# A change to a kernel

A Trainium2 kernel in raw Bass. Each change is traced through the code before it is run; then its result is given, and at the end why.

## The inputs

From the reference program:

~~~python
D_MODEL = 1024
BATCH = 1
SEQ = 512
DEPTH = 2
HEAD_DIM = 64
N_HEADS = D_MODEL // HEAD_DIM
N_SB_HEADS = N_HEADS // 2
N_DIL_HEADS = N_HEADS - N_SB_HEADS
N_FOX_HEADS = N_HEADS
D_ATTN = N_HEADS * HEAD_DIM
D_FF = -(-8 * D_MODEL // (3 * 256)) * 256
ROPE_THETA = 500000.0
ROT_DIM = HEAD_DIM // 4
Q_BLOCK = 128
DIL_PATTERNS = ((128, 1), (512, 4), (2048, 16))
RMS_EPS = 1e-5
N_EVEN = (DEPTH + 1) // 2
N_ODD = DEPTH // 2
kernel_name = "hybrid_stickbreak_dilated_fox_trunk"
_drawn_inputs = setup_inputs
def setup_inputs(seed: int = 0) -> dict:
    key = jax.random.key(seed)
    ks = jax.random.split(key, 12)
    f32 = jnp.float32
    res_scale = (2.0 * DEPTH) ** -0.5
    x = jax.random.normal(ks[0], (BATCH, SEQ, D_MODEL), f32)
    norm_mix = 1.0 + 0.02 * jax.random.normal(ks[1], (DEPTH, D_MODEL), f32)
    w_qkv_even = jax.random.normal(ks[2], (N_EVEN, D_MODEL, 3 * D_ATTN), f32) * D_MODEL ** -0.5
    w_o_even = jax.random.normal(ks[3], (N_EVEN, D_ATTN, D_MODEL), f32) * (D_ATTN ** -0.5 * res_scale)
    w_qkvf_odd = jax.random.normal(ks[4], (N_ODD, D_MODEL, 3 * D_ATTN + N_FOX_HEADS), f32) * D_MODEL ** -0.5
    b_forget = jax.random.uniform(ks[5], (N_ODD, N_FOX_HEADS), f32, minval=1.0, maxval=4.0)
    w_o_odd = jax.random.normal(ks[6], (N_ODD, D_ATTN, D_MODEL), f32) * (D_ATTN ** -0.5 * res_scale)
    norm_ffn = 1.0 + 0.02 * jax.random.normal(ks[7], (DEPTH, D_MODEL), f32)
    w_ffn_in = jax.random.normal(ks[8], (DEPTH, D_MODEL, 2 * D_FF), f32) * D_MODEL ** -0.5
    w_ffn_out = jax.random.normal(ks[9], (DEPTH, D_FF, D_MODEL), f32) * (D_FF ** -0.5 * res_scale)
    norm_final = 1.0 + 0.02 * jax.random.normal(ks[10], (D_MODEL,), f32)
    return {"x": x, "norm_mix": norm_mix, "w_qkv_even": w_qkv_even, "w_o_even": w_o_even,
            "w_qkvf_odd": w_qkvf_odd, "b_forget": b_forget, "w_o_odd": w_o_odd,
            "norm_ffn": norm_ffn, "w_ffn_in": w_ffn_in, "w_ffn_out": w_ffn_out,
            "norm_final": norm_final}
def setup_inputs(seed=0):
    import zlib
    import numpy as np
    out = dict(_drawn_inputs(seed))
    spreads = {}
    factors = {'norm_mix': 6.966, 'norm_ffn': 4.958, 'norm_final': 2.922}
    for name, (base, spread) in spreads.items():
        noise = np.random.default_rng([zlib.crc32(name.encode()), seed]).standard_normal(out[name].shape)
        drawn = base * np.exp(spread * noise) if base else spread * noise
        out[name] = __import__('jax').numpy.asarray(drawn.astype(out[name].dtype))
    for name, factor in factors.items():
        out[name] = (out[name] * factor).astype(out[name].dtype)
    return out
~~~

## The kernel

This version passes the check below. Parts that the changes do not touch are left out, as marked.

~~~python
from contextlib import ExitStack
import numpy as np
import concourse.bass as bass
from concourse import mybir
F32 = mybir.dt.float32
F32R = mybir.dt.float32r
BF16 = mybir.dt.bfloat16
ALU = mybir.AluOpType
ACT = mybir.ActivationFunctionType
AX = mybir.AxisListType.X
P = 128
D, T, DH, DFF, DEPTH = 1024, 512, 64, 2816, 2
NB = D // P
NT = T // P
NF = DFF // P
NPAIR = D // (2 * DH)
HEADS = 2 * NPAIR
STICK = NPAIR // 2
SCALE = DH ** -0.5
EPS = 1e-5
THETA = 500000.0
ROT = DH // 4
CONSTS = 7
MASKED = -1e30
POOL_OUT = 2
JOB = 8 * P
KW = [T - b * P for b in range(NT)]
KO = [sum(KW[:b]) for b in range(NT)]
# ... lines 29 to 31 left out
PACK = {4 * P: (0, 0), 3 * P: (1, 0), P: (1, 3 * P), 2 * P: (2, 0)}
KR, QR = (2, 3, 1, 0), (1, 0, 2, 3)
SIGNALS, DONE, PASSED = 3, (1, 2, 2, 3), (1, 3, 3, 4)
JV, JQK, JO, JIN, NOUT = 8, 2 * NPAIR, NB, 2 * NF, 3
# ... lines 36 to 40 left out
def loop(eng, start, end, body):
    if end - start == 1:
        body(start)
    elif end > start:
        with eng.Fori(start, end) as i:
            body(i)
def blk(i):
    return bass.ds(i, 1)
def trunk(nc, xt_d, gains_d, wa0_d, wa1_d, wf_d, win_d, wout_d, bf_d, rope_d, mult_d, masks_d, out_d):
    ctx = ExitStack()
    with ctx:
# ... lines 52 to 55 left out
        def sem(name):
            return ctx.enter_context(nc.semaphore(name))
# ... lines 58 to 68 left out
            assert used[0] <= NF * T
            return f_hi[:, a:a + n], f_lo[:, a:a + n]
        o_hi, o_lo = (v.rearrange("p (c t) -> p c t", c=NB) for v in parts(NB * T))
        pt = [parts(TRI) for _ in range(2)]
# ... lines 73 to 78 stand in the diff
        tmp = sb("tmp", [P, T])
        tmp2 = sb("tmp2", [P, T])
        tmp3 = sb("tmp3", [P, T])
        col_tmp = sb("col_tmp", [P, NT])
# ... lines 83 to 95 left out
        bforget = sb("bforget", [HEADS, 1])
# ... lines 97 to 100 left out
        f_rows = nc.dram_tensor("f_rows", (2, 4, HEADS, T), F32).ap()
        masks32 = v32[:, 0, :]
        zb = [[bank(f"zb{e}{b}") for b in range(3)] for e in range(2)]
        pb = bank("pb")
        ob = bank("ob")
        sums, col_sums = ob, zb[1][2]
# ... lines 107 to 111 left out
        def zt(e, w):
            b, at = PACK[w]
            return zb[e][b][:, at:at + w]
        x_loaded = [sem(f"x_loaded{i}") for i in range(4)]
        gains_loaded, const_loaded, const_ready, ones_ready = (sem(n) for n in ("gains_loaded", "const_loaded", "const_ready", "ones_ready"))
        w_loaded = [sem("w_loaded0"), sem("w_loaded1")]
        w_hi_ready, w_lo_ready, job_done = sem("w_hi_ready"), sem("w_lo_ready"), sem("job_done")
        h_hi_ready, h_lo_ready, x_new = sem("h_hi_ready"), sem("h_lo_ready"), sem("x_new")
        sq_ready, ssq_ready, ssq_summed, ln_done, rms_ready = (sem(n) for n in ("sq_ready", "ssq_ready", "ssq_summed", "ln_done", "rms_ready"))
        v_ready = sem("v_ready")
        qk_scaled, qk_hi_ready, qk_lo_ready, qk_dup_ready = (sem(n) for n in ("qk_scaled", "qk_hi_ready", "qk_lo_ready", "qk_dup_ready"))
        vs_hi_ready, vs_ready = sem("vs_hi_ready"), sem("vs_ready")
        z_ready, abs_ready, exp_done, ln_ready = (sem(n) for n in ("z_ready", "abs_ready", "exp_done", "ln_ready"))
        sp_ready, sp_hi_ready, sp_lo_ready = sem("sp_ready"), sem("sp_hi_ready"), sem("sp_lo_ready")
# ... lines 126 to 131 stand in the diff
        fg_step, fg_act, rows_stored, rows_loaded = (sem(n) for n in ("fg_step", "fg_act", "rows_stored", "rows_loaded"))
        eps_ready, col_ready, rms_raw, newton = sem("eps_ready"), sem("col_ready"), sem("rms_raw"), sem("newton")
        rows_clear, pool_out_ready = sem("rows_clear"), sem("pool_out_ready")
        rope_shuffled, rope_sin, mv2_clear = sem("rope_shuffled"), sem("rope_sin"), sem("mv2_clear")
# ... lines 136 to 141 stand in the diff
        def gate_cols(w):
            return w[:, g_job % 2, :].rearrange("p (c n) -> p c n", c=NB)[:, :, 0:HEADS]
        tmp_r = [v[0:HEADS, :] for v in (sp_hi[:, 0:T], sp_hi[:, T:2 * T], sp_lo[:, 0:T], sp_lo[:, T:2 * T], pt[1][0][:, 0:T])]
        block = ctx.enter_context(nc.Block())
# ... lines 146 to 150 left out
            return JOB0[L] + JATT[L]
        def ffn_out_job(L):
            return ffn_job(L) + JIN
        def own(e):
# ... lines 155 to 160 stand in the diff
            def tiles(i):
                e = i // 2
                return e, (tmp, tmp2)[i % 2], (st if is_st(kind, i) else mv)[e]
            if f_hi_part:
                for i in which:
                    e, t, to = tiles(i)
                    eng.wait_ge(qk_scaled, jn * 2 + (L * HEADS + 1 + i % 2))
                    if not isinstance(jn, int) or jn > 0:
                        eng.wait_ge(z_ready, jn * (2 * SIGNALS) + (L * HEADS + e - 1) * SIGNALS)
                    f_hi_part(to[own(e), :], t[own(e), :]).then_inc(qk_hi_ready, 1)
            if f_lo_part:
                for i in which:
                    e, t, hi = tiles(i)
                    eng.wait_ge(qk_hi_ready, jn * 4 + (4 * L * NPAIR + i + 1))
                    out = st[e][other(e), :] if is_st(kind, i) else mv2[e][own(e), :]
                    f_lo_part(out, t[own(e), :], hi[own(e), :].bitcast(F32)).then_inc(qk_lo_ready, 1)
            if f_dup:
                for i in which:
                    e, t, hi = tiles(i)
                    if not is_st(kind, i) or kind == "fox":
                        eng.wait_ge(qk_hi_ready, jn * 4 + (4 * L * NPAIR + i + 1))
                        out = st2[e][own(e), :] if is_st(kind, i) else mv[e][other(e), :]
                        f_dup(out, hi[own(e), :].bitcast(F32)).then_inc(qk_dup_ready, 1)
        @block.sync
        def _(sp):
            def load(n0, di, half, src, width=JOB):
# ... lines 187 to 190 left out
                sp.dma_start(w_raw[:, s, 0:width], src).then_inc(w_loaded[s], 16)
            def loads(n0, count, dram, first):
                def two(i):
                    for e in range(2):
                        load(n0 + e, i * 2, i, dram[blk(i * 2 + (first + e))].rearrange("o p n -> p (o n)"))
                loop(sp, 0, count // 2, two)
# ... lines 197 to 206 left out
            def f_load(j):
                for e in range(2):
                    for ab, rows in enumerate((st2[e], mv2[e])):
                        sp.dma_start(rows[DH * (1 - e):DH * (1 - e) + 4, :].bitcast(F32),
                                     f_rows[ab][:, blk(j * 2 + e), :].rearrange("r o t -> r (o t)")).then_inc(rows_loaded, 16)
            for L in range(DEPTH):
# ... lines 213 to 216 left out
                else:
# ... lines 218 to 223 left out
                    one, hi, lo, nhi, nlo = (tmp_r[i] for i in range(5))
                    for ab, rows in enumerate(((one, one, hi, lo), (nhi, nlo, one, one))):
                        for r, src in enumerate(rows):
                            sp.dma_start(f_rows[ab, r], src.bitcast(F32)).then_inc(rows_stored, 16)
# ... lines 228 to 233 left out
                    def pair(j):
                        for e in range(2):
                            r = JV + 5 + e
                            load(n + 1 + r, j * 2, j, wa[blk(j * 2 + r)].rearrange("o p n -> p (o n)"))
                        sp.wait_ge(z_ready, j * (2 * SIGNALS) + (HEADS + 2) * SIGNALS)
                        f_load(j + 1)
                    loop(sp, 0, NPAIR - 1, pair)
# ... lines 241 to 252 left out
            for m in (0, 1, 2, NB - 2, 3, 4, 5, NB - 1):
# ... lines 254 to 257 left out
                sp.dma_start(out_d[:, m, :], v32[:].rearrange("p a b -> p (a b)")[:, m * T:(m + 1) * T]).then_inc(out_stored, 16)
            sp.wait_ge(out_stored, 16 * NB)
        @block.tensor
        def _(pe):
            mm = nc.tensor.matmul
# ... lines 263 to 265 left out
            def product(out, s, chunks, hi, lo, start=True, stop=True, wait=None, at=0, ends=True):
                for c, k in enumerate(chunks, at):
# ... lines 268 to 270 left out
                    mm(out, wh, hi[:, k, :], start=start and c == at, stop=False)
                    mm(out, wh, lo[:, k, :], start=False, stop=False)
                    last = mm(out, wl, hi[:, k, :], start=False, stop=stop and c == at + len(chunks) - 1)
                if ends:
                    last.then_inc(job_done, 1)
# ... lines 276 to 280 left out
            def sum_squares(stage, cols):
                pe.wait_ge(ssq_ready, (stage + 1) * NB)
                last = mm(sums[:], ones[:], ssq[:], start=True, stop=True)
                if cols:
                    for t in range(NT):
                        last = mm(col_sums[:, t:t + 1], ssq[:, t * P:(t + 1) * P], ones[:, 0:1], start=True, stop=True)
                last.then_inc(ssq_summed, 1)
# ... lines 288 to 293 left out
            def scores(kind, S, e):
                order = list(range(NT) if kind != "stick" else reversed(range(NT)))
                for b in order:
                    at, w, move = ((slice(b * P, (b + 1) * P), KW[b], slice(b * P, T)) if kind == "stick" else
                                   (slice(b * P, (b + 1) * P), QW[b], slice(0, QW[b])))
                    out = zt(e, w)
                    mm(out, st[e][:, at], mv[e][:, move], start=w != 3 * P, stop=False, skip_group_check=True)
                    mm(out, (st2 if kind == "fox" else st)[e][:, at], mv2[e][:, move], start=False, stop=False,
                       skip_group_check=True)
                for n, b in enumerate(order):
                    w = KW[b] if kind == "stick" else QW[b]
                    mask, at = ((m_strict[:], slice(0, P)) if kind == "stick" else
                                (m_dil[:, T - w:T], slice(0, w)) if kind == "dil" else (m_causal[:], slice(w - P, w)))
                    last = mm(zt(e, w)[:, at], ident_b[:], mask, start=False, stop=True, skip_group_check=True)
                    if n:
                        last.then_inc(z_ready, 1)
            def suffix_sums(S, e):
                pe.wait_ge(sp_hi_ready, S * NT + NT)
                pe.wait_ge(sp_lo_ready, S * NT + NT)
                for b in reversed(range(NT)):
                    out = zt(e, KW[b])
                    for later in range(b + 1, NT):
                        for v in (sp_hi, sp_lo):
                            mm(out[:, (later - b) * P:KW[b]], neg_one, v[:, KO[later]:KO[later] + KW[later]],
                               start=False, stop=False, skip_group_check=True)
                    for v in (sp_hi, sp_lo):
                        last = mm(out, neg_tri, v[:, KO[b]:KO[b] + KW[b]],
                                  start=False, stop=v is sp_lo, skip_group_check=True)
                    if b < NT - 1:
                        last.then_inc(second_ready, 1)
            def transposes(S, e):
                pe.wait_ge(rows_ready, (S - 2 * STICK) * NT + NT)
                for b in range(NT):
                    for k in reversed(range(b + 1)):
                        last = nc.tensor.transpose(zt(e, KW[k])[:, (b - k) * P:(b - k + 1) * P],
                                                   s32[e][:, QO[b] + k * P:QO[b] + (k + 1) * P], ident[:])
                        if b == NT - 1 and k in (2, 0):
                            last.then_inc(second_ready, 2 - k // 2)
            def second(kind, S, e):
                (suffix_sums if kind == "stick" else transposes)(S, e)
            def values(S, kind, e):
                hi, lo = pt[e]
                for n, b in enumerate(KR):
                    X = S if kind == "stick" else S - 2 * STICK
# ... lines 338 to 351 stand in the diff
                        at=blocks[0], ends=blocks[-1] == NB - 1)
            def pair(L, kind, j, before=None, projects=2, first=False, fill=(), ropes=False):
                for e in range(2):
                    S = j * 2 + (L * HEADS + e)
                    pe.wait_ge(qk_lo_ready, j * 4 + (4 * L * NPAIR + 2 * e + 2))
                    pe.wait_ge(qk_dup_ready, j * 4 + (2 * NPAIR + 2 * e + 2) if kind == "fox" else j * 2 + (e + 1))
                    if e == 0 and kind == "fox":
                        pe.wait_ge(rows_loaded, j * 64 + 64)
                    if not first:
                        read(before, S - 2)
                    scores(kind, S, e)
                    if not (first and e == 0):
                        second(before if e == 0 else kind, S - 1, 1 - e)
                    if e < projects:
# ... lines 366 to 369 left out
                        else:
                            pe.wait_ge(qk_scaled, j * 2 + (L * HEADS + 3 + e))
                        product(pb[:], n0 % 2, range(NB), h_hi, h_lo)
                    elif fill:
                        if fill[0][0] == 0:
                            pe.wait_ge(qk_scaled, (L + 1) * HEADS)
# ... lines 376 to 383 stand in the diff
            pe.wait_ge(ones_ready, 1)
            for L in range(DEPTH):
                stage = 2 * L
                n = JOB0[L] + L
# ... lines 388 to 391 left out
                for half in range(2):
                    for c2 in range(4):
# ... lines 394 to 396 left out
                        for c in range(2):
# ... lines 398 to 401 left out
                            for t in range(NT):
                                out, tt = vb[half][t][:], slice(t * P, (t + 1) * P)
# ... lines 404 to 407 left out
                                mm(out, h_hi[:, k, tt], wh, start=k == 0, stop=False)
                                mm(out, h_hi[:, k, tt], wl, start=False, stop=False)
                                last = mm(out, h_lo[:, k, tt], wh, start=False, stop=k == NB - 1)
                        last.then_inc(job_done, 1)
# ... lines 412 to 420 left out
                if L == 0:
# ... lines 422 to 424 left out
                    loop(pe, 1, STICK - 1, lambda j: pair(0, "stick", j, "stick"))
                    pair(0, "stick", STICK - 1, "stick", ropes=True)
                    pair(0, "dil", STICK, "stick", ropes=True)
                    loop(pe, STICK + 1, NPAIR - 2, lambda j: pair(0, "dil", j, "dil", ropes=True))
                    pair(0, "dil", NPAIR - 2, "dil", projects=1, fill=FILL[0], ropes=True)
                    pair(0, "dil", NPAIR - 1, "dil", projects=0, fill=FILL[1])
                else:
                    pair(1, "fox", 0, first=True)
                    loop(pe, 1, NPAIR - 2, lambda j: pair(1, "fox", j, "fox"))
                    pair(1, "fox", NPAIR - 2, "fox", projects=1, fill=FILL[0])
                    pair(1, "fox", NPAIR - 1, "fox", projects=0, fill=FILL[1])
                S = (L + 1) * HEADS
                read("fox", S - 2)
# ... lines 438 to 446 stand in the diff
                def added(stage, i, e):
                    pe.wait_ge(x_new, i * 2 + ((stage - 1) * NB + e - 1))
                nj = out_job(L)
                def out_tiles(i):
                    for e in range(2):
                        added(stage + 1, i, e)
                        job_ready(nj + e, i * 2)
                        product(outs[e][:], (nj + e) % 2, range(NB), o_hi, o_lo)
                loop(pe, 1, NB // 2, out_tiles)
# ... lines 456 to 469 left out
                loop(pe, 1, NF // 2, in_tiles)
# ... lines 471 to 486 left out
                loop(pe, 1, NB // 2, ffn_tiles)
            sum_squares(2 * DEPTH, False)
        @block.scalar
        def _(act):
            f = nc.scalar.activation
            def alone():
                nc.scalar.nop(nofuse=True)
            def split(n0, di=0, half=0, width=JOB, view=None):
# ... lines 495 to 499 left out
                f(view(w_hi), view(w_raw), ACT.Copy).then_inc(w_hi_ready, 1)
            def squares(stage, m, e, first=False):
                if not first:
                    act.wait_ge(ssq_ready, m + (stage * NB - 1))
                    alone()
                f((tmp, tmp2)[e][:], x[:, m if isinstance(m, slice) else blk(m), :], ACT.Square).then_inc(sq_ready, 1)
            def gained(stage, m, e):
                g = gains[:, stage, blk(m)]
                if stage < 2 * DEPTH:
                    f(h_hi[:, blk(m), :], x[:, blk(m), :], ACT.Copy, scale=g).then_inc(h_hi_ready, 1)
                else:
                    f(y32[:, blk(m), :], x[:, blk(m), :], ACT.Copy, scale=g).then_inc(h_hi_ready, 1)
            def inverse_rms(stage, cols, lns):
                act.wait_ge(ssq_summed, stage + 1)
                f(rms[:], sums[:], ACT.Ln, bias=eps[:], scale=1.0 / D).then_inc(ln_done, 1)
                if cols:
                    f(rms_col[:], col_sums[:, 0:NT], ACT.Ln, bias=eps[:], scale=1.0 / D).then_inc(ln_done, 1)
                    act.wait_ge(ln_done, lns + 2)
# ... lines 518 to 528 stand in the diff
                    c = slice(KO[b], KO[b] + KW[b])
                    if kind == "stick":
                        f(s32[e][:, c], zt(e, KW[b]), ACT.Exp).then_inc(stick_exp, 1)
                    else:
                        f(pt[e][0][:, c], zt(e, KW[b]), ACT.Copy).then_inc(pt_hi_ready, 1)
            def hi_part(to, x):
                return f(to, x, ACT.Copy)
            def pair(L, kind, j, before=None, splits=True):
                for e in range(2):
# ... lines 538 to 552 stand in the diff
                        X = S - 2 * STICK
                        for n, b in enumerate(QR):
                            act.wait_ge(max_ready, X * NT + PASSED[n])
                            sums = {"accum_out": rsum[:, b:b + 1]} if kind == "fox" else {}
                            f(buf[:, QO[b]:QO[b] + QW[b]], zt(e, QW[b]), ACT.Exp,
                              bias=nmax[:, b:b + 1], **sums).then_inc(rows_exp, 1)
                    if splits and kind != "stick":
                        pieces(act, hi_part, None, None, L, kind, j + 1, range(1, 4) if e else range(1))
                    if splits and kind == "stick":
                        split(first_qk_job(L) + 4 + e, j * 2, j)
                    if kind == "dil":
                        for n, b in enumerate(QR):
                            act.wait_ge(rows_inv, X * NT + (n + 1))
                            c = slice(QO[b], QO[b] + QW[b])
                            f(buf[:, c], buf[:, c], ACT.Copy, scale=rinv[:, b:b + 1]).then_inc(rows_ready, 1)
                    if kind == "stick":
                        for n, b in enumerate(KR):
                            act.wait_ge(abs_ready, S * NT + (n + 1))
                            c = slice(KO[b], KO[b] + KW[b])
                            f(buf[:, c], buf[:, c], ACT.Exp, scale=-1.0).then_inc(exp_done, 1)
                        for n, b in enumerate(KR):
                            act.wait_ge(exp_done, S * NT + (n + 1))
                            c = slice(KO[b], KO[b] + KW[b])
# ... lines 576 to 587 left out
            for dst, a, b in ((m_dil[:], 0, T), (m_causal[:], T, T + P), (m_strict[:], T + P, T + 2 * P),
                              (ident_b[:], T + 2 * P, T + 3 * P), (ident[:], T + 2 * P, T + 3 * P), (neg_tri, T + 3 * P, D)):
                f(dst, masks32[:, a:b], ACT.Copy).then_inc(const_ready, 1)
            f(neg_one, ones[:], ACT.Copy, scale=-1.0).then_inc(const_ready, 1)
            for L in range(DEPTH):
# ... lines 593 to 595 left out
                if L == 1:
# ... lines 597 to 605 left out
                    f(tmp_r[0], fg_one, ACT.Copy).then_inc(fg_act, 1)
                    act.wait_ge(fg_step, 7)
                    f(tmp_r[3], tmp_r[1].bitcast(F32), ACT.Copy, scale=-1.0).then_inc(fg_act, 1)
                    f(tmp_r[4], tmp_r[2].bitcast(F32), ACT.Copy, scale=-1.0).then_inc(fg_act, 1)
                for c in range(1 + L, JV):
# ... lines 611 to 616 left out
                    if c == 4:
                        act.wait_ge(col_ready, L + 1)
                        act.wait_ge(job_done, n + 4)
                        for t in range(NT):
                            f(v32[:, t, 0:T], vb[0][t][:], ACT.Copy, scale=rms_col[:, t:t + 1]).then_inc(v_ready, 1)
                act.wait_ge(job_done, n + JV)
                for t in range(NT):
                    f(v32[:, t, T:D], vb[1][t][:], ACT.Copy, scale=rms_col[:, t:t + 1]).then_inc(v_ready, 1)
# ... lines 625 to 627 left out
                if L == 0:
                    pair(0, "stick", 0)
                    loop(act, 1, STICK, lambda j: pair(0, "stick", j, "stick"))
                    pair(0, "dil", STICK, "stick")
                    loop(act, STICK + 1, NPAIR - 1, lambda j: pair(0, "dil", j, "dil"))
                    pair(0, "dil", NPAIR - 1, "dil", splits=False)
                else:
                    pair(1, "fox", 0)
                    loop(act, 1, NPAIR - 1, lambda j: pair(1, "fox", j, "fox"))
# ... lines 637 to 643 stand in the diff
                    if stage == 2 * DEPTH:
                        squares(stage, m, e)
                    gained(stage, m, e)
                    if stage < 2 * DEPTH:
# ... lines 648 to 653 left out
                loop(act, 0, NB // 2, out_tiles)
                nj = ffn_job(L)
                def in_tile(i, first=False):
# ... lines 657 to 667 left out
                    alone()
                    f(f_hi[:].rearrange("p (c t) -> p c t", c=NF)[:, blk(i), :], tmp[:], ACT.Copy).then_inc(f_hi_ready, 1)
                in_tile(0, first=True)
                loop(act, 1, NF, in_tile)
                nj = ffn_out_job(L)
                def ffn_tiles(i, last=False):
                    for e in range(2):
                        for c in range(NOUT):
                            k = NOUT * e + c + 1
                            if last and L == DEPTH - 1 and k == 2 * NOUT:
                                break
                            a, b = OUT_CHUNKS[k % NOUT]
                            if last and k == 2 * NOUT:
# ... lines 681 to 684 left out
                loop(act, 0, NB // 2 - 1, ffn_tiles)
                ffn_tiles(NB // 2 - 1, last=True)
# ... lines 687 to 689 left out
        def _(dve):
            v = nc.vector
            def split(n0, di=0, width=JOB, view=None):
# ... lines 693 to 695 left out
                v.tensor_tensor(view(w_lo), view(w_raw), view(w_hi).bitcast(F32), ALU.subtract).then_inc(w_lo_ready, 1)
            def gained(stage, m):
                dve.wait_ge(h_hi_ready, m + (stage * NB + 1))
                v.scalar_tensor_tensor(h_lo[:, blk(m), :], x[:, blk(m), :], gains[:, stage, blk(m)],
                                       h_hi[:, blk(m), :].bitcast(F32), ALU.mult, ALU.subtract).then_inc(h_lo_ready, 1)
            def refine(stage, cols):
# ... lines 702 to 707 left out
                def steps(y, sums, t):
                    step(v.tensor_tensor(t, y, y, ALU.mult))
                    step(v.scalar_tensor_tensor(t, sums, D * EPS, t, ALU.add, ALU.mult))
                    step(v.tensor_scalar(t, t, -0.5 / D, 1.5, ALU.mult, ALU.add))
# ... lines 712 to 714 left out
                steps(rms[:], sums[:], tmp3[:]).then_inc(rms_ready, 1)
# ... lines 716 to 718 left out
            def scaled(L, kind, j, e, src=pb, alone=True):
                dve.wait_ge(job_done, j * 2 + (first_qk_job(L) + e + 1))
                sc, to = ((SCALE, tmp), (1.0, tmp2))[e]
                if kind == "dil":
                    r = (j - STICK) * 2 + e
                    v.scalar_tensor_tensor(to[:], src[:], sc, cosr[:], ALU.mult, ALU.mult)
                    v.stream_shuffle(tmp3[:], src[:], SWAP).then_inc(rope_shuffled, 1)
                    if alone:
                        dve.wait_ge(rope_shuffled, r + 1)
                        v.scalar_tensor_tensor(tmp3[:], tmp3[:], sc, sinr[:], ALU.mult, ALU.mult).then_inc(rope_sin, 1)
                        dve.wait_ge(rope_sin, r + 1)
                        v.tensor_tensor(to[:], to[:], tmp3[:], ALU.add).then_inc(qk_scaled, 1)
                else:
# ... lines 732 to 741 stand in the diff
                    hi, lo = pt[e]
                    if kind == "stick":
                        dve.wait_ge(stick_exp, S * NT + (n + 1))
                        v.tensor_copy(hi[:, c], s32[e][:, c]).then_inc(a_hi_ready, 1)
                    else:
                        dve.wait_ge(pt_hi_ready, (S - 2 * STICK) * NT + PASSED[n])
                        v.tensor_tensor(lo[:, c], zt(e, KW[b]), hi[:, c].bitcast(F32), ALU.subtract).then_inc(pt_lo_ready, 1)
            def pair(L, kind, j, next_kind, before=None, splits=True):
                for e in range(2):
                    S = j * 2 + (L * HEADS + e)
                    X = S - 2 * STICK
                    buf = s32[e]
                    if next_kind:
                        dve.wait_ge(qk_lo_ready, j * 4 + (4 * L * NPAIR + 4))
                        if next_kind == kind == "dil":
# ... lines 757 to 764 stand in the diff
                        for n, b in enumerate(QR):
                            dve.wait_ge(z_ready, S * SIGNALS + DONE[n])
                            v.tensor_reduce(nmax[:, b:b + 1], zt(e, QW[b]), AX, ALU.max, negate=True).then_inc(max_ready, 1)
                    if kind == "stick":
                        pieces(dve, v.tensor_copy, lo_part, v.tensor_copy, L, next_kind, j + 1, range(1, 4) if e else range(1))
                    if before or e == 1:
                        finish(before if e == 0 else kind, S - 1, 1 - e)
                    if kind != "stick" and next_kind:
                        pieces(dve, None, None, v.tensor_copy, L, next_kind, j + 1, range(1, 4) if e else range(1))
                    if splits and kind == "stick":
                        split(first_qk_job(L) + 4 + e, j * 2)
                    if kind == "stick":
                        if before or e == 1:
                            dve.wait_ge(second_ready, S * SIGNALS)
                        def high(n):
                            b = KR[n]
                            dve.wait_ge(sp_ready, S * NT + (n + 1))
                            c = slice(KO[b], KO[b] + KW[b])
                            v.tensor_copy(sp_hi[:, c], buf[:, c]).then_inc(sp_hi_ready, 1)
                        for n, b in enumerate(KR):
                            dve.wait_ge(ln_ready, S * NT + (n + 1))
                            c = slice(KO[b], KO[b] + KW[b])
                            v.scalar_tensor_tensor(buf[:, c], zt(e, KW[b]), 0.0, buf[:, c], ALU.max, ALU.add).then_inc(sp_ready, 1)
# ... lines 788 to 790 left out
                    else:
# ... lines 792 to 794 left out
                        def normalised(n):
                            b = QR[n]
                            dve.wait_ge(rows_inv, X * NT + (n + 1))
                            c = slice(QO[b], QO[b] + QW[b])
                            v.tensor_scalar(buf[:, c], buf[:, c], rinv[:, b:b + 1], None, ALU.mult).then_inc(rows_ready, 1)
                        for n, b in enumerate(QR):
                            dve.wait_ge(rows_exp, X * NT + (n + 1))
                            c = slice(QO[b], QO[b] + QW[b])
                            if kind == "dil":
# ... lines 804 to 812 left out
                        if kind == "dil":
# ... lines 814 to 818 left out
            for e in range(2):
                last = v.memset(mv2[e][other(e), :].bitcast(F32), 0.0)
            last.then_inc(mv2_clear, 1)
# ... lines 822 to 827 left out
            for L in range(DEPTH):
# ... lines 829 to 831 left out
                if L == 1:
# ... lines 833 to 837 left out
                    v.tensor_tensor(fg_z, logits[0:HEADS, :], rms[0:HEADS, :], ALU.mult).then_inc(fg_step, 1)
                    dve.wait_ge(fg_step, 1)
                    v.tensor_scalar(fg_z, fg_z, bforget[:], None, ALU.add).then_inc(fg_step, 1)
# ... lines 841 to 843 left out
                    v.scalar_tensor_tensor(fg_z, fg_z, 0.0, fg_soft, ALU.min, ALU.subtract).then_inc(fg_step, 1)
                    split(n + 2)
                    dve.wait_ge(fg_step, 4)
                    v.tensor_tensor_scan(fg_sum, fg_one, fg_z, 0.0, ALU.mult, ALU.add).then_inc(fg_step, 1)
# ... lines 848 to 850 left out
                    v.tensor_tensor(tmp_r[2], fg_sum, tmp_r[1].bitcast(F32), ALU.subtract).then_inc(fg_step, 1)
# ... lines 852 to 864 left out
                kind = ("stick", "fox")[L]
                split(fq + 1)
                scaled(L, kind, 0, 0, src=first_tiles[0])
                split(fq + 2)
                scaled(L, kind, 0, 1, src=first_tiles[1])
                pieces(dve, v.tensor_copy, lo_part, v.tensor_copy, L, kind, 0, range(4))
                split(fq + 3)
                if L == 0:
                    pair(0, "stick", 0, "stick")
                    loop(dve, 1, STICK - 1, lambda j: pair(0, "stick", j, "stick", "stick"))
                    pair(0, "stick", STICK - 1, "dil", "stick")
                    pair(0, "dil", STICK, "dil", "stick")
                    loop(dve, STICK + 1, NPAIR - 1, lambda j: pair(0, "dil", j, "dil", "dil"))
                    pair(0, "dil", NPAIR - 1, None, "dil", splits=False)
                else:
                    pair(1, "fox", 0, "fox")
                    loop(dve, 1, NPAIR - 1, lambda j: pair(1, "fox", j, "fox", "fox"))
# ... lines 882 to 888 stand in the diff
                    if between:
                        between()
                    if stage < 2 * DEPTH:
                        gained(stage, m)
# ... lines 893 to 899 left out
                loop(dve, 1, NB // 2, out_tiles)
                nj = ffn_job(L)
                def in_tile(i, e, first=False):
# ... lines 903 to 921 left out
                    v.tensor_tensor(f_lo[:].rearrange("p (c t) -> p c t", c=NF)[:, blk(i), :], tmp[:],
                                    f_hi[:].rearrange("p (c t) -> p c t", c=NF)[:, blk(i), :].bitcast(F32),
                                    ALU.subtract).then_inc(f_lo_ready, 1)
# ... lines 925 to 929 left out
                loop(dve, 1, NF // 2, in_tiles)
                nj = ffn_out_job(L)
                def ffn_tiles(i, last=False):
                    for e in range(2):
                        for c in range(NOUT):
                            k = NOUT * e + c + 1
                            if last and L == DEPTH - 1 and k == 2 * NOUT:
                                break
                            a, b = OUT_CHUNKS[k % NOUT]
                            if last and k == 2 * NOUT:
# ... lines 940 to 943 left out
                loop(dve, 0, NB // 2 - 1, ffn_tiles)
                ffn_tiles(NB // 2 - 1, last=True)
# ... lines 946 to 949 left out
        def _(pool):
            g = nc.gpsimd
            def squares(stage, m, e, first=False):
# ... lines 953 to 958 left out
                else:
                    pool.wait_ge(ssq_ready, m + stage * NB)
                    g.tensor_tensor(ssq[:], ssq[:], sq, ALU.add).then_inc(ssq_ready, 1)
            def stage_squares(stage):
# ... lines 963 to 966 left out
                loop(pool, 1, NB // 2, two)
            def low(S, e, ready, hi, lo, done):
                for n, b in enumerate(KR):
                    pool.wait_ge(ready, S * NT + (n + 1))
                    c = slice(KO[b], KO[b] + KW[b])
                    g.tensor_tensor(lo[:, c], s32[e][:, c], hi[:, c].bitcast(F32), ALU.subtract).then_inc(done, 1)
            def weights(S, e):
                low(S, e, a_hi_ready, *pt[e], a_lo_ready)
            def stick_pair(j, first=False):
                for e in range(2):
                    S = j * 2 + e
                    if not (first and e == 0):
                        weights(S - 1, 1 - e)
# ... lines 980 to 986 stand in the diff
                        pool.wait_ge(rope_shuffled, r + 1)
                        g.tensor_tensor(tmp3[:], tmp3[:], (sin_q, sinr[:])[e], ALU.mult).then_inc(rope_sin, 1)
                        pool.wait_ge(rope_sin, r + 1)
                        to = (tmp, tmp2)[e]
                        g.tensor_tensor(to[:], to[:], tmp3[:], ALU.add).then_inc(qk_scaled, 1)
                        pool.wait_ge(qk_scaled, j * 2 + (3 + e))
                    n0 = first_qk_job(L) + 4 + e
                    s = n0 % 2
                    pool.wait_ge(w_hi_ready, j * 2 + (n0 + 1))
# ... lines 996 to 1001 stand in the diff
                    for i in (range(1, 4) if e else range(1)):
                        if i:
                            pool.wait_ge(qk_lo_ready, j * 4 + (4 * L * NPAIR + 4 + i))
                        pieces(pool, None, lo_part, None, L, kind, j + 1, range(i, i + 1))
                    pool.wait_ge(qk_lo_ready, j * 4 + (4 * L * NPAIR + 5 + (3 if e else 0)))
            stage_squares(0)
            stick_pair(0, first=True)
            loop(pool, 1, STICK, stick_pair)
            pool.wait_ge(rope_ready, 3)
            softmax_pair(0, "dil", STICK, finish=True)
            loop(pool, STICK + 1, NPAIR - 1, lambda j: softmax_pair(0, "dil", j))
            for stage in range(1, 2 * DEPTH + 1):
                stage_squares(stage)
                if stage == 2:
                    pool.wait_ge(job_done, JOB0[1])
                    pool.wait_ge(ssq_ready, 3 * NB)
                    for side, rows in enumerate((st2[0], mv2[0], st2[1], mv2[1])):
                        if side == 2:
# ... lines 1020 to 1026 stand in the diff
def _tables():
    q = np.arange(P)[:, None]
    k = np.arange(T)[None, :] - (T - P)
    dist = q - k
    mult = ((dist >= 0) & (dist <= 128)).astype(np.float32)
    mult += (dist >= 0) & (dist % 4 == 0)
    mult += (dist >= 0) & (dist % 16 == 0)
    dil = np.where(mult > 0, 0.0, MASKED)
# ... lines 1035 to 1038 left out
    masks = np.concatenate([dil, causal, strict, np.eye(P), tri], 1).astype(np.float32)
# ... lines 1040 to 1045 left out
    for h in (0, DH):
# ... lines 1047 to 1057 left out
def kernel(x, norm_mix, w_qkv_even, w_o_even, w_qkvf_odd, b_forget, w_o_odd, norm_ffn, w_ffn_in, w_ffn_out, norm_final):
# ... lines 1059 to 1063 left out
    wf = a(w_qkvf_odd)[0][:, 3 * D:].reshape(NB, P, HEADS).transpose(1, 0, 2)
# ... lines 1065 to 1085 left out
~~~

## The check

Each version is built for the chip and then run in the instruction-level simulator with its race detector on. The run must end, and the outputs must be finite and agree with the reference within bounds. A version can fail by a data race, a semaphore race, a deadlock, NaN or inf, wrong values, a read of memory that it has not written, or a refusal by the build. The simulator fills memory that was never written with NaN and refuses most reads of bytes that still belong to an earlier tile. The race detector takes semaphore waits and drains, with what follows from them, as order. Queue order serves between TensorE's matmuls and transposes, except in the row-tile case below; on another engine it does not order a compute instruction's write after an earlier compute instruction's read, whatever the distance. It also counts as data races, when nothing orders them, two engines on one PSUM bank and 32-partition quadrant, reads included; two matmuls from different row tiles of one tiling mode into one bank and quadrant; and two Pool instructions in which different Q7 cores both read or both write the same 16 partitions, the cores being counted from each operand's start partition. A wait on an engine's compute instruction covers its earlier compute instructions. Most reads of SBUF or PSUM bytes last written under another tensor's name are refused, padding included.

## Change 1, to the kernel above

~~~diff
--- before.py
+++ after.py
@@ -73,6 +73,7 @@
         sp_hi, sp_lo = parts(TRI)
         st, mv, mv2, st2 = (parts(T) for _ in range(4))
         v_hi, v_lo = (v.rearrange("p (c t) -> p c t", c=NT) for v in parts(NT * P))
+        v_st = (v_hi, v_lo)
         neg_tri, neg_one = parts(P)
         v32 = sb("v32", [P, NT, D])
         s32 = [sb(f"s32_{i}", [P, TRI]) for i in range(2)]
@@ -126,6 +127,7 @@
         max_ready, rows_exp, rows_mult, rows_inv, rows_ready = (sem(n) for n in ("max_ready", "rows_exp", "rows_mult", "rows_inv", "rows_ready"))
         a_hi_ready, a_lo_ready = sem("a_hi_ready"), sem("a_lo_ready")
         second_ready, stick_exp, pt_hi_ready, pt_lo_ready = (sem(n) for n in ("second_ready", "stick_exp", "pt_hi_ready", "pt_lo_ready"))
+        o_moved, o_added, o_lo_last = sem("o_moved"), sem("o_added"), sem("o_lo_last")
         o_summed, o_hi_ready, o_lo_ready = sem("o_summed"), sem("o_hi_ready"), sem("o_lo_ready")
         g_scaled, g_sig, g_silu, u_scaled, act_ready, f_hi_ready, f_lo_ready = (sem(n) for n in (
             "g_scaled", "g_sig", "g_silu", "u_scaled", "act_ready", "f_hi_ready", "f_lo_ready"))
@@ -136,6 +138,7 @@
         rope_ready, out_ready, out_stored = sem("rope_ready"), sem("out_ready"), sem("out_stored")
         f_gate, f_sig, f_silu, f_up = s32[0][:, 0:T], s32[0][:, T:2 * T], s32[1][:, 0:T], s32[1][:, T:2 * T]
         fg_z, fg_soft, fg_sum, fg_one = (v[0:HEADS, :] for v in (f_gate, f_sig, f_silu, f_up))
+        o32 = tmp3
         sin_q = ssq[:]
         y32 = v32[:].rearrange("p a b -> p (a b)").rearrange("p (m t) -> p m t", m=NB)
         g_job = JOB0[1]
@@ -155,6 +158,9 @@
             return slice(DH * e, DH * (e + 1))
         def other(e):
             return own(1 - e)
+        last_four = 2 * HEADS - 4
+        def o_lo_done(S):
+            return (o_lo_last, S - last_four + 1) if isinstance(S, int) and S >= last_four else (o_lo_ready, S + 1)
         def is_st(kind, i):
             return (i % 2 == 1) == (kind == "stick")
         def pieces(eng, f_hi_part, f_lo_part, f_dup, L, kind, jn, which):
@@ -338,14 +344,24 @@
                     pe.wait_ge(a_hi_ready if kind == "stick" else pt_hi_ready, X * NT + (n + 1))
                     pe.wait_ge(a_lo_ready if kind == "stick" else pt_lo_ready, X * NT + (n + 1))
                     out, c = ob[:, b * P:T], slice(KO[b], KO[b] + KW[b])
-                    mm(out, v_hi[:, b, :], hi[:, c], start=n == 0, stop=False, skip_group_check=True)
-                    mm(out, v_hi[:, b, :], lo[:, c], start=False, stop=False, skip_group_check=True)
-                    last = mm(out, v_lo[:, b, :], hi[:, c], start=False, stop=n == NT - 1, skip_group_check=True)
+                    if kind == "fox":
+                        mm(out, v_st[e][:, b, :], hi[:, c], start=n == 0, stop=False, skip_group_check=True)
+                        last = mm(out, v_st[e][:, b, :], lo[:, c], start=False, stop=n == NT - 1, skip_group_check=True)
+                    else:
+                        mm(out, v_hi[:, b, :], hi[:, c], start=n == 0, stop=False, skip_group_check=True)
+                        mm(out, v_hi[:, b, :], lo[:, c], start=False, stop=False, skip_group_check=True)
+                        last = mm(out, v_lo[:, b, :], hi[:, c], start=False, stop=n == NT - 1, skip_group_check=True)
                 last.then_inc(o_summed, 1)
+            def ob_read(kind, S):
+                if kind == "fox":
+                    pe.wait_ge(o_added, S - HEADS)
+                else:
+                    pe.wait_ge(o_hi_ready, S)
+                    pe.wait_ge(o_lo_ready, S)
             def out_part(L, n, blocks):
                 def wait(k):
                     pe.wait_ge(o_hi_ready, L * HEADS + 2 * k + 2)
-                    pe.wait_ge(o_lo_ready, L * HEADS + 2 * k + 2)
+                    pe.wait_ge(*o_lo_done(L * HEADS + 2 * k + 1))
                 job = out_job(L) + n
                 job_ready(job, 0)
                 product(outs[n][:], job % 2, blocks, o_hi, o_lo, start=blocks[0] == 0, stop=blocks[-1] == NB - 1, wait=wait,
@@ -376,8 +392,7 @@
                         out_part(L, 0, fill[e - projects])
                     if not (first and e == 0):
                         if not first:
-                            pe.wait_ge(o_hi_ready, S - 1)
-                            pe.wait_ge(o_lo_ready, S - 1)
+                            ob_read(kind, S - 1)
                         if e == 1:
                             pe.wait_ge(vs_ready, j + (L * NPAIR + 1))
                         values(S - 1, before if e == 0 else kind, 1 - e)
@@ -438,9 +453,8 @@
                 out_part(L, 1, range(0, 2))
                 second("fox", S - 1, 1)
                 out_part(L, 1, range(2, 5))
-                pe.wait_ge(o_hi_ready, S - 1)
-                pe.wait_ge(o_lo_ready, S - 1)
-                values(S - 1, "fox", 1)
+                ob_read(("dil", "fox")[L], S - 1)
+                values(S - 1, ("dil", "fox")[L], 1)
                 out_part(L, 1, range(5, 6))
                 out_part(L, 0, range(7, 8))
                 out_part(L, 1, range(6, 8))
@@ -518,11 +532,18 @@
                     f(rms_col[:], rms_col[:], ACT.Exp, scale=-0.5)
                 act.wait_ge(ln_done, lns + 1)
                 f(rms[:], rms[:], ACT.Exp, scale=-0.5).then_inc(rms_raw, 1)
-            def heads_out(S, e, at):
+            def heads_out(kind, S, e, at):
                 act.wait_ge(o_summed, S + 1)
+                if kind == "fox":
+                    act.wait_ge(*o_lo_done(S - 2))
+                    f(o32[own(e), :], ob[other(e), :], ACT.Copy).then_inc(o_moved, 1)
+                else:
+                    alone()
+                    f(o_hi[own(e), at, :], ob[own(e), :], ACT.Copy).then_inc(o_hi_ready, 1)
+            def heads_hi(S, e, at):
+                act.wait_ge(o_added, S + (1 - HEADS))
                 alone()
-                r = slice(DH * e, DH * (e + 1))
-                f(o_hi[r, at, :], ob[r, :], ACT.Copy).then_inc(o_hi_ready, 1)
+                f(o_hi[own(e), at, :], o32[own(e), :], ACT.Copy).then_inc(o_hi_ready, 1)
             def finish(kind, S, e):
                 for n, b in enumerate(KR):
                     act.wait_ge(second_ready, S * SIGNALS + DONE[n])
@@ -538,15 +559,22 @@
                     S = j * 2 + (L * HEADS + e)
                     buf = s32[e]
                     if before:
-                        heads_out(S - 2, e, blk(j - 1))
+                        heads_out(before, S - 2, e, blk(j - 1))
                     if e == 1:
-                        f(v_hi[:], v32[:, :, bass.ds(j * P, P)], ACT.Copy).then_inc(vs_hi_ready, 1)
+                        if kind == "fox":
+                            for h in range(2):
+                                last = f(v_st[h][:, :, own(h)], v32[:, :, bass.ds(j * P + h * DH, DH)], ACT.Copy)
+                            last.then_inc(vs_hi_ready, 1)
+                        else:
+                            f(v_hi[:], v32[:, :, bass.ds(j * P, P)], ACT.Copy).then_inc(vs_hi_ready, 1)
                     if splits and kind != "stick":
                         split(first_qk_job(L) + 4 + e, j * 2, j)
                     if kind == "stick":
                         for n, b in enumerate(KR):
                             act.wait_ge(z_ready, S * SIGNALS + DONE[n])
                             f(buf[:, KO[b]:KO[b] + KW[b]], zt(e, KW[b]), ACT.Abs).then_inc(abs_ready, 1)
+                    if before == "fox":
+                        heads_hi(S - 2, e, blk(j - 1))
                     if before or e == 1:
                         finish(before if e == 0 else kind, S - 1, 1 - e)
                     if kind != "stick":
@@ -637,7 +665,9 @@
                     pair(1, "fox", NPAIR - 1, "fox", splits=False)
                 finish("fox", (L + 1) * HEADS - 1, 1)
                 for e in range(2):
-                    heads_out((L + 1) * HEADS - 2 + e, e, blk(NPAIR - 1))
+                    heads_out(("dil", "fox")[L], (L + 1) * HEADS - 2 + e, e, blk(NPAIR - 1))
+                    if L == 1:
+                        heads_hi((L + 1) * HEADS - 2 + e, e, blk(NPAIR - 1))
                 def tail(stage, m, e):
                     act.wait_ge(x_new, m + ((stage - 1) * NB + 1))
                     alone()
@@ -732,10 +762,16 @@
                     v.scalar_tensor_tensor(to[:], src[:], sc, rms[:], ALU.mult, ALU.mult).then_inc(qk_scaled, 1)
             def lo_part(to, x, hi):
                 return v.tensor_tensor(to, x, hi, ALU.subtract)
-            def heads_out(S, e, at):
-                dve.wait_ge(o_hi_ready, S + 1)
-                r = slice(DH * e, DH * (e + 1))
-                v.tensor_tensor(o_lo[r, at, :], ob[r, :], o_hi[r, at, :].bitcast(F32), ALU.subtract).then_inc(o_lo_ready, 1)
+            def heads_out(kind, S, e, at, low=True):
+                src = ob
+                if kind == "fox":
+                    src = o32
+                    dve.wait_ge(o_moved, S + (1 - HEADS))
+                    v.tensor_tensor(o32[own(e), :], ob[own(e), :], o32[own(e), :], ALU.add).then_inc(o_added, 1)
+                if low:
+                    dve.wait_ge(o_hi_ready, S + 1)
+                    v.tensor_tensor(o_lo[own(e), at, :], src[own(e), :], o_hi[own(e), at, :].bitcast(F32),
+                                    ALU.subtract).then_inc(o_lo_done(S)[0], 1)
             def finish(kind, S, e):
                 for n, b in enumerate(KR):
                     c = slice(KO[b], KO[b] + KW[b])
@@ -757,8 +793,14 @@
                             dve.wait_ge(qk_scaled, j * 2 + (2 + e))
                         scaled(L, next_kind, j + 1, e, alone=kind == "stick")
                     if before:
-                        heads_out(S - 2, e, blk(j - 1))
-                    if e == 1:
+                        heads_out(before, S - 2, e, blk(j - 1), low=kind != "fox" or not splits)
+                    if e == 1 and kind == "fox":
+                        dve.wait_ge(vs_hi_ready, j + (L * NPAIR + 1))
+                        for h in range(2):
+                            last = v.tensor_tensor(v_st[h][:, :, other(h)], v32[:, :, bass.ds(j * P + h * DH, DH)],
+                                                   v_st[h][:, :, own(h)].bitcast(F32), ALU.subtract)
+                        last.then_inc(vs_ready, 1)
+                    elif e == 1:
                         dve.wait_ge(vs_hi_ready, j + (L * NPAIR + 1))
                         v.tensor_tensor(v_lo[:], v32[:, :, bass.ds(j * P, P)], v_hi[:].bitcast(F32), ALU.subtract).then_inc(vs_ready, 1)
                     if kind != "stick":
@@ -882,7 +924,7 @@
                     pair(1, "fox", NPAIR - 1, None, "fox", splits=False)
                 finish("fox", (L + 1) * HEADS - 1, 1)
                 for e in range(2):
-                    heads_out((L + 1) * HEADS - 2 + e, e, blk(NPAIR - 1))
+                    heads_out(("dil", "fox")[L], (L + 1) * HEADS - 2 + e, e, blk(NPAIR - 1))
                 def tail(stage, m, e, done, di, between=None):
                     dve.wait_ge(job_done, di + (done + 1))
                     v.tensor_tensor(x[:, blk(m), :], x[:, blk(m), :], outs[e][:], ALU.add).then_inc(x_new, 1)
@@ -980,7 +1022,7 @@
                     low(S, e, sp_hi_ready, sp_hi, sp_lo, sp_lo_ready)
             def lo_part(to, x, hi):
                 return g.tensor_tensor(to, x, hi, ALU.subtract)
-            def softmax_pair(L, kind, j, finish=False):
+            def softmax_pair(L, kind, j, finish=False, first=False):
                 for e in range(2):
                     if kind == "dil":
                         r = (j - STICK) * 2 + (2 + e)
@@ -996,6 +1038,12 @@
                     pool.wait_ge(w_lo_ready, j * 2 + n0)
                     g.tensor_tensor(w_lo[:, s], w_raw[:, s], w_hi[:, s].bitcast(F32), ALU.subtract).then_inc(w_lo_ready, 1)
                     pool.wait_ge(w_lo_ready, j * 2 + (n0 + 1))
+                    if kind == "fox" and not first:
+                        S = j * 2 + (HEADS + e - 2)
+                        pool.wait_ge(o_hi_ready, S + 1)
+                        g.tensor_tensor(o_lo[own(e), blk(j - 1), :], o32[own(e), :], o_hi[own(e), blk(j - 1), :].bitcast(F32),
+                                        ALU.subtract).then_inc(o_lo_ready, 1)
+                        pool.wait_ge(o_lo_ready, S + 1)
                     if finish and e == 0:
                         weights(2 * STICK - 1, 1)
                         pool.wait_ge(a_lo_ready, 2 * STICK * NT)
@@ -1020,7 +1068,8 @@
                             pool.wait_ge(rows_clear, 2)
                         g.memset(rows[other(side // 2), :].bitcast(F32), 0.0).then_inc(rows_clear, 1)
                     pool.wait_ge(rows_clear, 4)
-                    loop(pool, 0, NPAIR - 1, lambda j: softmax_pair(1, "fox", j))
+                    softmax_pair(1, "fox", 0, first=True)
+                    loop(pool, 1, NPAIR - 1, lambda j: softmax_pair(1, "fox", j))
             pool.wait_ge(rms_ready, 2 * DEPTH + 1)
             for m in range(NB - POOL_OUT, NB):
                 g.tensor_tensor(y32[:, m, :], y32[:, m, :], rms[:], ALU.mult).then_inc(pool_out_ready, 1)
~~~

### Trace

1. The hunks, in order.
- `v_st = (v_hi, v_lo)` gives a second Python name to existing SBUF views.
- Three semaphores are new: `o_moved`, `o_added`, `o_lo_last`.
- `o32 = tmp3` reuses the f32 scratch. `o_lo_done(S)` picks `o_lo_ready` or, from head 28, `o_lo_last`.
- TensorE `values` does two matmuls per block for fox. `ob_read` and `out_part` waits change, and the tail passes the real kind.
- ScalarE: `heads_out` moves half of `ob` to `o32`, `heads_hi` is new, and the V split goes per head.
- VectorE: an add into `o32`, the low part made optional, the V low parts per head.
- Pool: a low part of `o` in fox pairs 1 to 6, with pair 0 peeled.

2. Mathematics of `values`. For h=0, ScalarE writes `v_st[0][:, :, 0:64]` = hi(V0), and VectorE writes `v_st[0][:, :, 64:128]` = V0 - hi. For h=1, `v_st[1]` columns 64:128 hold hi(V1) and 0:64 hold the low part. The source offsets are `j * P + h * DH`, so head 2j+h in both. The output rows are the stationary columns: `ob[own(e)]` = hi·(p_hi+p_lo), `ob[other(e)]` = lo·(p_hi+p_lo). `o32[own(e)]` takes the second, and the add brings in the first. The sum is V·p, now including the lo·lo term. The values are right, and the accumulation flags keep `start=n == 0` and `stop=n == NT - 1` on the last matmul.

3. Does the V overwrite meet a late reader? ScalarE at pair j, e=1 has S=16+2j+1 and first runs `heads_out(S-2)`, waiting `o_summed` >= S-1. Head S-2 is the last user of the former V, so both halves are free. At j=0 there is no `before`; the layer 0 tail waited `o_summed` 16, and the FFN output matmuls, which read these columns later, are covered by ScalarE's `x_new` waits. VectorE waits `vs_hi_ready`, placed on the second of the two copies, which covers the first. `vs_ready` sits on the last subtract. TensorE waits it at e=1. Ordered.

4. Operand legality. The ScalarE copy reads PSUM partitions 64-127 and writes SBUF 0-63, or the reverse. The starts are 0 and 64 with 64 lanes, the same crossing `f_dup` makes. The VectorE add has one PSUM input, within the limit in the Trainium skill's PSUM page. Pool reads `o32`, `o_hi` and writes `o_lo`, all SBUF. The shapes [64,512] against [64,1,512] match the earlier `ob` form.

5. Semaphore counts for the first fox trips. j=1, e=0: ScalarE argument S=16, `o_lo_done(14)` = (`o_lo_ready`, 15). Layer 0 gave 16, so it passes. `o_moved` becomes 1; VectorE waits S+1-16=1, adds, `o_added`=1; `heads_hi` waits 1, and `o_hi_ready` becomes 17. Pool waits 17 with S=2+14=16, writes, and `o_lo_ready` becomes 17. TensorE at S=18 runs `ob_read("fox", 17)`: `o_added` >= 1. That means head 16 is out of `ob` before `values(17)`. Good.

6. Middle and last trips. Pool j=6 handles 26 and 27, so `o_lo_ready` ends at 28. VectorE in the loop has `low` false, since `splits` is True and kind is fox. In pair 7 `splits=False`, so it handles 28 and 29 with integer S and increments `o_lo_last` to 1 and 2; the tail gives 3 and 4. ScalarE: argument 28 waits `o_lo_ready` 27, 29 waits 28, 30 waits `o_lo_last` 1, 31 waits 2. `out_part` k=5 waits (`o_lo_ready`, 28), k=6 (`o_lo_last`, 2), k=7 (`o_lo_last`, 4). No head has two writers or none, and each semaphore has one incrementing engine at a time.

7. Is `o32` overwritten too early? ScalarE writes `own(e)` for head S after `o_lo_done(S-2)`, the same half's previous use. That low part followed `o_hi_ready`, which followed ScalarE's own read, itself after `o_added`. So even the same-engine write after read is covered by a wait. The neighbouring head uses the other half. Within VectorE, the low read of its own add lies behind `o_hi_ready`.

8. Other users of `tmp3`. The rope work in layer 0 and `refine` at stage 2 precede the scaling of q and k on VectorE, hence `o_summed`. Stage 3's `refine` follows `ssq_summed`, which needs output products that waited for `o_lo_last` 4. Uses of `tmp3` in left-out FFN lines, if any, cannot be seen.

9. `ob` collisions. ScalarE reads `other(e)` only after `o_summed`; VectorE reads `own(e)` after `o_moved`. TensorE resumes after `o_added`, which carries both. The last call is `ob_read("fox", 31)`, `o_added` >= 15, meaning heads 16 to 30. In layer 0 the kind is dil and both old waits remain; `values(..., "dil", ...)` keeps the same X and the three-matmul path.

10. Removed waits: does another buffer lose its order? VectorE no longer waits `o_hi_ready` in the fox loop. The next overwrite of `nmax` needs ScalarE past the exponentials of S-1. `o_moved` is incremented by ScalarE at the start of iteration S, after those exponentials, so the wait on it supplies the same point. TensorE's `o_added` wait inherits it.

11. Pool's core rule. At e=1 the low part starts at partition 64, so cores 0-3 serve 64-127, against cores 4-7 in the full-width weight subtract. Before it stands `pool.wait_ge(w_lo_ready, j * 2 + (n0 + 1))`, after it `pool.wait_ge(o_lo_ready, S + 1)`. Both sides are fenced, as the check requires where different Q7 cores both read or both write the same 16 partitions.

12. Could a cycle form? In pair j, ScalarE's `heads_hi` needs VectorE's add, which needs `scaled` for pair j+1. At e=1 that job is projected by TensorE in pair j, e=0, before its fill. Pool's low part needs `heads_hi`, and outside Pool its later pieces are waited for only in pair j+1, by TensorE's scores and by VectorE's `qk_lo_ready` wait. ScalarE's wait on `o_lo_done(S-2)` refers to Pool's pair j-1. In pair 7, VectorE waits `o_hi_ready` 29; ScalarE reaches `heads_hi(28)` after only `o_added` 13, already given. At the tail, `heads_out(31)` needs `values(31)`, which needs `o_added` 15, given before VectorE's wait for `o_hi_ready` 31. The exact `FILL` ranges are left out; in pair 6, e=1, heads up to 27 can complete without that fill, and in pair 7, e=1, heads up to 29 likewise.

13. Weighing. No fault is found in counts, values, operands or order. The riskiest access is ScalarE's overwrite of `o32` while Pool may still read it, closed by `act.wait_ge(*o_lo_done(S - 2))`. What remains is the unseen FFN and `FILL` lines. The forecast is a pass.

Verdict before the run: it passes the check (chance of passing: 88 in 100).

### Result

The version passed the check.

## Why change 1 passed

A near version failed with a semaphore race:

~~~text
SemaphoreRace: DVE (I-7304) increments semaphore 150:o_lo_ready from 28 to 29 and is not ordered after Pool (I-8059)'s wait for it >= 28, which can be met by Pool (I-8049) (incremented it to 28) and also by this update: on hardware the wait may pass after either.
~~~

From that version to this one:

~~~diff
--- before.py
+++ after.py
@@ -128,5 +128,5 @@
         a_hi_ready, a_lo_ready = sem("a_hi_ready"), sem("a_lo_ready")
         second_ready, stick_exp, pt_hi_ready, pt_lo_ready = (sem(n) for n in ("second_ready", "stick_exp", "pt_hi_ready", "pt_lo_ready"))
-        o_moved, o_added = sem("o_moved"), sem("o_added")
+        o_moved, o_added, o_lo_last = sem("o_moved"), sem("o_added"), sem("o_lo_last")
         o_summed, o_hi_ready, o_lo_ready = sem("o_summed"), sem("o_hi_ready"), sem("o_lo_ready")
         g_scaled, g_sig, g_silu, u_scaled, act_ready, f_hi_ready, f_lo_ready = (sem(n) for n in (
@@ -159,4 +159,7 @@
         def other(e):
             return own(1 - e)
+        last_four = 2 * HEADS - 4
+        def o_lo_done(S):
+            return (o_lo_last, S - last_four + 1) if isinstance(S, int) and S >= last_four else (o_lo_ready, S + 1)
         def is_st(kind, i):
             return (i % 2 == 1) == (kind == "stick")
@@ -359,5 +362,5 @@
                 def wait(k):
                     pe.wait_ge(o_hi_ready, L * HEADS + 2 * k + 2)
-                    pe.wait_ge(o_lo_ready, L * HEADS + 2 * k + 2)
+                    pe.wait_ge(*o_lo_done(L * HEADS + 2 * k + 1))
                 job = out_job(L) + n
                 job_ready(job, 0)
@@ -533,5 +536,5 @@
                 act.wait_ge(o_summed, S + 1)
                 if kind == "fox":
-                    act.wait_ge(o_lo_ready, S - 1)
+                    act.wait_ge(*o_lo_done(S - 2))
                     f(o32[own(e), :], ob[other(e), :], ACT.Copy).then_inc(o_moved, 1)
                 else:
@@ -769,5 +772,5 @@
                     dve.wait_ge(o_hi_ready, S + 1)
                     v.tensor_tensor(o_lo[own(e), at, :], src[own(e), :], o_hi[own(e), at, :].bitcast(F32),
-                                    ALU.subtract).then_inc(o_lo_ready, 1)
+                                    ALU.subtract).then_inc(o_lo_done(S)[0], 1)
             def finish(kind, S, e):
                 for n, b in enumerate(KR):
~~~

The easiest place to break is the low-part handover after head 27. Pool increments `o_lo_ready` for heads 16 to 27. In pair 7 and the tail, VectorE takes over for heads 28 to 31.

In the near version both engines raised `o_lo_ready`. Before moving head 28, ScalarE waited only for 27, so VectorE could add its count while Pool's head 27 was unfinished. The message reports this: DVE I-7304 (28 to 29) is not ordered after the wait for >= 28 at Pool I-8059, likely `pool.wait_ge(o_lo_ready, S + 1)` with S=27. The deciding rule is the message's: a wait that another update can also meet is a race when that update is ordered after neither the wait nor the increments that the wait counted.

Here VectorE's increment is `.then_inc(o_lo_done(S)[0], 1)`, which selects `o_lo_last` from head 28 on. `o_lo_ready` therefore stops at 28, with Pool making its last twelve increments, and `o_lo_last` runs 1 to 4 from VectorE alone. The readers follow: `act.wait_ge(*o_lo_done(S - 2))` gives 27 and 28 on `o_lo_ready`, then 1 and 2 on `o_lo_last`, and `out_part` waits 28, 2 and 4 for k = 5, 6 and 7.

At the earlier handover, VectorE to Pool at 16, Pool first waits `o_hi_ready` 17. That count follows the layer 0 low parts, whose o values TensorE awaited in `out_part`.

On a chip. No chip run of this version is shown, and a pass in the simulator leaves that open.

The trace in hindsight. The forecast was right. Step 6 came closest to the deciding fact: it recounts correctly that `o_lo_ready` ends at 28 and `o_lo_last` reaches 4, with the matching waits of ScalarE and `out_part`. It gives "one incrementing engine at a time" as a finding but never asks whether VectorE's count for head 28 could meet a wait meant for Pool's head 27, nor tests the order of the handover at 16. So the reason for the second semaphore is only partly reached. Steps 8 and 12 left FFN uses of `tmp3` and the `FILL` ranges open; the pass settles both for the simulator.

To carry over. When the job that raises a counting semaphore moves from one engine to another, check that the new engine's first increment is ordered, for every wait that the old engine's last counts must meet, after that wait or after the increments that it counts, or that it goes to a semaphore of its own with each reader's threshold remapped.
